# Last layer's output rows: the residual finish of the first two row blocks moved into the side-task queue, with a drain at the end of the kernel

A Trainium2 kernel in Tile, reviewed for correctness before it was run.

## The reference

~~~python
import math
import jax, jax.numpy as jnp
from jax import lax
import numpy as np
D_MODEL = 2048
BATCH = 1
SEQ = 512
DEPTH = 2
HEAD_DIM = 128
RET_HEADS = 6
RET_W = RET_HEADS * HEAD_DIM
RET_CHUNK = 128
DIFF_HEADS = 4
DIFF_QK = HEAD_DIM // 2
DIFF_W = DIFF_HEADS * HEAD_DIM
Q_BLOCK = 128
LRU_W = 768
LRU_BLOCKS = 8
LRU_BW = LRU_W // LRU_BLOCKS
CONV_W = 4
LRU_C = 8.0
D_MIX = RET_W + DIFF_W + LRU_W
SPLIT_SIZES = (RET_W, RET_W, RET_W, RET_W,
               DIFF_W, DIFF_W, DIFF_W, DIFF_W,
               LRU_W, LRU_W)
D_IN = sum(SPLIT_SIZES)
ROPE_THETA = 10000.0
EPS = 1e-6
kernel_name = "hybrid_retention_diffattn_rglru_block"
def rms_norm(x, g=None):
    x32 = x.astype(jnp.float32)
    y = x32 * lax.rsqrt(jnp.mean(x32 * x32, axis=-1, keepdims=True) + EPS)
    if g is not None:
        y = y * g.astype(jnp.float32)
    return y.astype(x.dtype)
def rope(x, positions, inv_freq):
    ang = positions.astype(jnp.float32)[..., None] * inv_freq
    cos = jnp.cos(ang)[:, :, None, :].astype(x.dtype)
    sin = jnp.sin(ang)[:, :, None, :].astype(x.dtype)
    x1, x2 = jnp.split(x, 2, axis=-1)
    return jnp.concatenate([x1 * cos - x2 * sin, x2 * cos + x1 * sin], axis=-1)
def retention(q, k, v, positions):
    B, S, H, D = q.shape
    dt = q.dtype
    inv = 1.0 / (ROPE_THETA ** jnp.linspace(0.0, 1.0, D // 2, dtype=jnp.float32))
    q = rope(q, positions, inv)
    k = rope(k, positions, inv) * (D ** -0.5)
    log_g = jnp.log1p(-jnp.power(2.0, -5.0 - jnp.arange(H, dtype=jnp.float32)))
    C = RET_CHUNK
    N = S // C
    idx = jnp.arange(C, dtype=jnp.float32)
    rel = idx[:, None] - idx[None, :]
    intra_decay = jnp.where(rel[None] >= 0,
                            jnp.exp(jnp.maximum(rel, 0.0)[None] * log_g[:, None, None]),
                            0.0).astype(dt)
    qc = q.reshape(B, N, C, H, D)
    kc = k.reshape(B, N, C, H, D)
    vc = v.reshape(B, N, C, H, D)
    scores = jnp.einsum('bnihd,bnjhd->bnhij', qc, kc) * intra_decay
    o_intra = jnp.einsum('bnhij,bnjhe->bnihe', scores, vc)
    k_w = jnp.exp((C - 1.0 - idx)[:, None] * log_g[None, :]).astype(dt)
    kv = jnp.einsum('bnjhd,bnjhe->nbhde', kc * k_w[:, :, None], vc)
    chunk_decay = jnp.exp(C * log_g)[None, :, None, None].astype(kv.dtype)
    def step(state, kv_n):
        return state * chunk_decay + kv_n, state
    _, s_prev = lax.scan(step, jnp.zeros_like(kv[0]), kv)
    q_w = jnp.exp((idx + 1.0)[:, None] * log_g[None, :]).astype(dt)
    o_cross = jnp.einsum('bnihd,nbhde->bnihe', qc * q_w[:, :, None], s_prev)
    return (o_intra + o_cross).reshape(B, S, H, D)
def diff_attention(q, k, v, positions, lam):
    B, S, H, _, DQ = q.shape
    inv = 1.0 / (ROPE_THETA ** (jnp.arange(0, DQ, 2, dtype=jnp.float32) / DQ))
    q = rope(q.reshape(B, S, H * 2, DQ), positions, inv).reshape(B, S, H, 2, DQ) * (DQ ** -0.5)
    k = rope(k.reshape(B, S, H * 2, DQ), positions, inv).reshape(B, S, H, 2, DQ)
    kpos = jnp.arange(S)
    def block(i):
        qb = lax.dynamic_slice_in_dim(q, i * Q_BLOCK, Q_BLOCK, axis=1)
        s = jnp.einsum('bqhcd,bkhcd->bhcqk', qb, k).astype(jnp.float32)
        qpos = i * Q_BLOCK + jnp.arange(Q_BLOCK)
        s = jnp.where(kpos[None, :] <= qpos[:, None], s, -jnp.inf)
        p = jax.nn.softmax(s, axis=-1)
        w = p[:, :, 0] - lam * p[:, :, 1]
        return jnp.einsum('bhqk,bkhe->bqhe', w.astype(v.dtype), v)
    o = lax.map(block, jnp.arange(S // Q_BLOCK))
    return jnp.transpose(o, (1, 0, 2, 3, 4)).reshape(B, S, H, v.shape[-1])
def rg_lru(x, conv_w, conv_b, wa, ba, wx, bx, lam):
    B, S, W = x.shape
    xp = jnp.pad(x, ((0, 0), (CONV_W - 1, 0), (0, 0)))
    xc = conv_b + xp[:, 0:S] * conv_w[0]
    for j in range(1, CONV_W):
        xc = xc + xp[:, j:j + S] * conv_w[j]
    xb = xc.reshape(B, S, LRU_BLOCKS, LRU_BW)
    r = jax.nn.sigmoid(jnp.einsum('bsnk,nkj->bsnj', xb, wa).reshape(B, S, W) + ba)
    i = jax.nn.sigmoid(jnp.einsum('bsnk,nkj->bsnj', xb, wx).reshape(B, S, W) + bx)
    log_a = (LRU_C * r.astype(jnp.float32)) * jax.nn.log_sigmoid(lam.astype(jnp.float32))
    a = jnp.exp(log_a)
    mult = jnp.sqrt(-jnp.expm1(2.0 * log_a))
    b = mult * (i * xc).astype(jnp.float32)
    def combine(left, right):
        a1, b1 = left
        a2, b2 = right
        return a1 * a2, a2 * b1 + b2
    _, h = lax.associative_scan(combine, (a, b), axis=1)
    return h.astype(x.dtype)
def setup_inputs(seed: int = 0) -> dict:
    key = jax.random.key(seed)
    ks = jax.random.split(key, 20)
    f32 = jnp.float32
    x = jax.random.normal(ks[0], (BATCH, SEQ, D_MODEL), f32)
    positions = jnp.broadcast_to(jnp.arange(SEQ, dtype=jnp.int32), (BATCH, SEQ))
    pre_norm_g = 1.0 + 0.05 * jax.random.normal(ks[1], (DEPTH, D_MODEL), f32)
    w_in = jax.random.normal(ks[2], (DEPTH, D_MODEL, D_IN), f32) * (D_MODEL ** -0.5)
    diff_lambda_q1 = 0.1 * jax.random.normal(ks[3], (DEPTH, DIFF_QK), f32)
    diff_lambda_k1 = 0.1 * jax.random.normal(ks[4], (DEPTH, DIFF_QK), f32)
    diff_lambda_q2 = 0.1 * jax.random.normal(ks[5], (DEPTH, DIFF_QK), f32)
    diff_lambda_k2 = 0.1 * jax.random.normal(ks[6], (DEPTH, DIFF_QK), f32)
    diff_subln_g = 1.0 + 0.05 * jax.random.normal(ks[7], (DEPTH, HEAD_DIM), f32)
    lru_conv_w = jax.random.normal(ks[8], (DEPTH, CONV_W, LRU_W), f32) * (CONV_W ** -0.5)
    lru_conv_b = 0.01 * jax.random.normal(ks[9], (DEPTH, LRU_W), f32)
    lru_wa = jax.random.normal(ks[10], (DEPTH, LRU_BLOCKS, LRU_BW, LRU_BW), f32) * (LRU_BW ** -0.5)
    lru_ba = 0.01 * jax.random.normal(ks[11], (DEPTH, LRU_W), f32)
    lru_wx = jax.random.normal(ks[12], (DEPTH, LRU_BLOCKS, LRU_BW, LRU_BW), f32) * (LRU_BW ** -0.5)
    lru_bx = 0.01 * jax.random.normal(ks[13], (DEPTH, LRU_W), f32)
    u = jax.random.uniform(ks[14], (DEPTH, LRU_W), f32, minval=0.9, maxval=0.999)
    s = u ** (1.0 / LRU_C)
    lru_lambda = jnp.log(s) - jnp.log1p(-s)
    w_out = jax.random.normal(ks[15], (DEPTH, D_MIX, D_MODEL), f32) * (D_MIX ** -0.5)
    post_norm_g = 1.0 + 0.05 * jax.random.normal(ks[16], (DEPTH, D_MODEL), f32)
    return {"x": x, "positions": positions, "pre_norm_g": pre_norm_g, "w_in": w_in,
            "diff_lambda_q1": diff_lambda_q1, "diff_lambda_k1": diff_lambda_k1,
            "diff_lambda_q2": diff_lambda_q2, "diff_lambda_k2": diff_lambda_k2,
            "diff_subln_g": diff_subln_g, "lru_conv_w": lru_conv_w, "lru_conv_b": lru_conv_b,
            "lru_wa": lru_wa, "lru_ba": lru_ba, "lru_wx": lru_wx, "lru_bx": lru_bx,
            "lru_lambda": lru_lambda, "w_out": w_out, "post_norm_g": post_norm_g}
def reference(x, positions, pre_norm_g, w_in, diff_lambda_q1, diff_lambda_k1,
              diff_lambda_q2, diff_lambda_k2, diff_subln_g, lru_conv_w, lru_conv_b,
              lru_wa, lru_ba, lru_wx, lru_bx, lru_lambda, w_out, post_norm_g):
    B, S, _ = x.shape
    split_idx = [int(v) for v in np.cumsum(SPLIT_SIZES)[:-1]]
    for l in range(DEPTH):
        h = rms_norm(x, pre_norm_g[l])
        proj = jnp.einsum('bsd,de->bse', h, w_in[l])
        (rq, rk, rv, rg, dq, dk, dv, dg, lx, lg) = jnp.split(proj, split_idx, axis=-1)
        ro = retention(rq.reshape(B, S, RET_HEADS, HEAD_DIM),
                       rk.reshape(B, S, RET_HEADS, HEAD_DIM),
                       rv.reshape(B, S, RET_HEADS, HEAD_DIM), positions)
        ret_out = rms_norm(ro).reshape(B, S, RET_W) * jax.nn.silu(rg)
        lam_init = 0.8 - 0.6 * math.exp(-0.3 * l)
        lam = (jnp.exp(jnp.sum(diff_lambda_q1[l] * diff_lambda_k1[l]).astype(jnp.float32))
               - jnp.exp(jnp.sum(diff_lambda_q2[l] * diff_lambda_k2[l]).astype(jnp.float32))
               + lam_init)
        do = diff_attention(dq.reshape(B, S, DIFF_HEADS, 2, DIFF_QK),
                            dk.reshape(B, S, DIFF_HEADS, 2, DIFF_QK),
                            dv.reshape(B, S, DIFF_HEADS, HEAD_DIM), positions, lam)
        diff_out = (rms_norm(do, diff_subln_g[l]) * (1.0 - lam_init)).reshape(B, S, DIFF_W) * jax.nn.silu(dg)
        lru_out = rg_lru(lx, lru_conv_w[l], lru_conv_b[l], lru_wa[l], lru_ba[l],
                         lru_wx[l], lru_bx[l], lru_lambda[l]) * jax.nn.silu(lg)
        mixed = jnp.concatenate([ret_out, diff_out, lru_out], axis=-1)
        y = jnp.einsum('bse,ed->bsd', mixed, w_out[l])
        x = x + rms_norm(y, post_norm_g[l])
    return x
_drawn_inputs = setup_inputs
def setup_inputs(seed=0):
    import zlib
    import numpy as np
    out = dict(_drawn_inputs(seed))
    spreads = {}
    factors = {'lru_ba': 49.682, 'lru_bx': 29.224}
    for name, (base, spread) in spreads.items():
        noise = np.random.default_rng([zlib.crc32(name.encode()), seed]).standard_normal(out[name].shape)
        drawn = base * np.exp(spread * noise) if base else spread * noise
        out[name] = __import__('jax').numpy.asarray(drawn.astype(out[name].dtype))
    for name, factor in factors.items():
        out[name] = (out[name] * factor).astype(out[name].dtype)
    return out
~~~

## The kernel before

This version passed the check below.

Parts that the change does not touch are left out, as marked.

~~~python
import math
from collections import deque
from itertools import chain
from contextlib import ExitStack
from fractions import Fraction
import numpy as np
import concourse.bass as bass
import concourse.tile as tile
from concourse import mybir
from concourse._compat import with_exitstack
F32 = mybir.dt.float32
F32R = mybir.dt.float32r
I32 = mybir.dt.int32
BF16 = mybir.dt.bfloat16
AF = mybir.ActivationFunctionType
ALU = mybir.AluOpType
AX = mybir.AxisListType
PSUM = bass.MemoryType.PSUM
DRAM = bass.MemoryType.DRAM
P = 128
DM = 2048
S = 512
DEPTH = 2
NK = DM // P
NT = S // P
D_MIX = 2048
RET_H = 6
DIFF_H = 4
LRU_W = 768
LRU_T = LRU_W // P
BW = 96
EPS = 1e-6
NU = 77
WBUFS = 3
NEXT, ADD, LOAD = 1, 2, 4
NWARM = 9
NPOOL = 4
LEAD, SLEAD, RLEAD, NLEAD = 4, 8, 6, 2
DEFER = 3
HP = 300
XLEAD = {0: 0, 1: 1, 2: 2, 4: 3, 5: 4, 6: 5}
C_RQ, C_RV, C_RG, C_DQ, C_DK, C_DV, C_DG, C_LX = 0, 1536, 2304, 3072, 3584, 4096, 4608, 5120
K_LRU, K_RET, K_DIFF = 0, 6, 12
PP_G, PP_CW, PP_CB, PP_BA, PP_BX, PP_LAM, PP_SUB, PP_SB, PP_N = 0, 16, 40, 46, 52, 58, 64, 65, 69
CP_INV, CP_SGN, CP_KW, CP_KD, CP_G1, CP_G2, CP_N = 0, 1, 2, 8, 14, 20, 26
CM_ID, CM_RET, CM_DIFF, CM_N = 0, 128, 256, 768
_INV_RET = [
# ... lines 48 to 56 left out
_INV_DIFF = [
# ... lines 58 to 62 left out
def _pieces(scale, bits, count):
# ... lines 64 to 66 left out
    for _ in range(count):
        unit /= 2 ** bits
        q = rest // unit * unit
        rest -= q
        out.append(float(q))
    return out
class Pass:
# ... lines 74 to 81 left out
SUM_OF = {S1_T1: 0, S2_T2: 1, S3_T3: 2, S4_B22: 3}
UNITS = [(A11_B11, c) for c in range(4)] + [
    (s, c) for both in ((S1_T1, S3_T3), (S2_T2, S4_B22), (A12_B21, A22_T4)) for c in range(4) for s in both]
@with_exitstack
def tile_hybrid_trunk(ctx, tc, x, xt, pos, ppar, lamqk, w_in, gw, w_out, postg, cp, cm, out):
    nc = tc.nc
    V, A, G, T = nc.vector, nc.scalar, nc.gpsimd, nc.tensor
    ctx.enter_context(tc.manual_schedule(engines={mybir.EngineType.SP}))
    const = ctx.enter_context(tc.tile_pool(name="const", bufs=1))
    up = ctx.enter_context(tc.tile_pool(name="up", bufs=NU))
    wp = ctx.enter_context(tc.tile_pool(name="wp", bufs=WBUFS))
    tp = ctx.enter_context(tc.tile_pool(name="tp", bufs=12))
    pb = ctx.enter_context(tc.tile_pool(name="pb", bufs=4, space=PSUM))
    pm = ctx.enter_context(tc.tile_pool(name="pm", bufs=3, space=PSUM))
    pa = ctx.enter_context(tc.tile_pool(name="pa", bufs=1, space=PSUM))
    dp = ctx.enter_context(tc.tile_pool(name="dp", bufs=1, space=DRAM))
# ... lines 98 to 101 left out
    def U(s, dt=F32):
        return up.tile([P, S], dt, tag="u", name=nm(s))
    def tiny(s, n):
        t = tp.tile([P, 32], F32, tag="tiny", name=nm(s))
        return t[:, :n]
    def SM(s):
        return pm.tile([P, S], F32, tag="sm", name=nm(s))
    x2 = x.rearrange("b s d -> (b s) d")
    out2 = out.rearrange("b s d -> (b s) d")
    xs = dp.tile([S, DM], F32, name="xs")
    cmt = const.tile([P, CM_N], F32, name="cmt")
    cpt = const.tile([P, CP_N], F32, name="cpt")
# ... lines 114 to 116 left out
    for l in range(DEPTH):
        pp.append(const.tile([P, PP_N], F32, name=f"pp{l}"))
    nc.scalar.dma_start(pp[0], ppar[0])
    mhalf = const.tile([P, 8], F32, name="mhalf")
    G.memset(mhalf, -0.5)
    ones = const.tile([P, 1], F32, name="ones")
    G.memset(ones, 1.0)
    A.activation(ones, ones, AF.Identity)
    ones2 = const.tile([P, 1], F32, name="ones2")
# ... lines 126 to 131 left out
    def load_raw(src):
        raw = wp.tile([P, 2, S], F32, tag="raw", name=nm("raw"))
        nc.sync.dma_start(raw, src.rearrange("p (k c) -> p k c", k=2))
        return raw
    def split_tiles():
        return (wp.tile([P, 2, S], F32R, tag="whi", name=nm("whi")),
                wp.tile([P, 2, S], F32R, tag="wlo", name=nm("wlo")))
# ... lines 139 to 141 left out
    def load_chunk(i):
# ... lines 143 to 153 left out
        else:
            src = p.wsrc[0].rearrange("p (k c) -> p k c", k=2)
            raw = wp.tile([P, 2, S], F32, tag="raw", name=nm("raw"))
# ... lines 157 to 163 left out
    def load_unit(i):
        p, (s, c) = chunk_list[i]
        w1, w2 = p.w
        if s == A11_B11:
            src = p.x[c] = [U("wx"), U("wx")]
            for kk in range(2):
                nc.sync.dma_start(src[kk], w1[c][:, kk * S:(kk + 1) * S])
        elif s == S1_T1:
            p.kept[c] = load_raw(w2[c])
        elif s == S2_T2:
            p.kept[c] = load_raw(w2[c + 4])
        elif s == A12_B21:
            p.kept[c] = load_raw(w1[c + 4])
        yield
# ... lines 178 to 196 left out
    def ensure(i):
        for step, more in ((0, 0), (1, 0), (2, 0), (3, 0), (0, NEXT), (1, NEXT), (2, NEXT), (0, ADD), (1, ADD), (0, LOAD)):
            while loaded[step] <= min(i + more, len(chunk_list) - 1):
# ... lines 200 to 204 left out
                loaded[step] += 1
    side = deque()
    def pump(n=1):
        for _ in range(n):
            for g in list(side)[:1]:
                try:
                    next(g)
                except StopIteration:
                    side.remove(g)
    def drain():
        while side:
            pump()
    def until(done):
        while not done():
            assert side
            pump()
    cbase = [0]
    def run_pass(p):
        nb = len(p.banks)
        ps = {b: pb.tile([P, S], F32, tag="big", name=nm("big")) for b in p.banks}
# ... lines 225 to 261 left out
    def run_pair(p, begin, loads):
# ... lines 263 to 304 left out
        for n, (s, c) in enumerate(UNITS):
            if (s, c) in begin:
                task = begin[s, c]()
                if task is not None:
                    side.append(task)
            if s in SUM_OF:
                until(lambda: (SUM_OF[s], c) in p.sums.parts)
            ensure(base + n + 2)
            hi, lo = chunk_tiles.pop(base + n)
            for t in range(2):
                if c == 0:
                    ps[s, t] = pb.tile([P, S], F32, tag="big", name=nm("big"))
# ... lines 317 to 325 left out
            if n in (11, 19, 27):
                side.append({11: join_first, 19: join_right, 27: join_left}[n]())
            if n > 11:
                next(loads)
# ... lines 330 to 372 left out
    cos_r = const.tile([P, S], F32, name="cos_r")
    sin_r = const.tile([P, S], F32, name="sin_r")
    cos_d = const.tile([P, S], F32, name="cos_d")
    sin_d = const.tile([P, S], F32, name="sin_d")
# ... lines 377 to 437 left out
    ssx = const.tile([P, NT, 4], F32, name="ssx")
    ssy = const.tile([P, NT, 4], F32, name="ssy")
    msy = const.tile([P, NT], F32, name="msy")
    rstd = const.tile([P, NT], F32, name="rstd")
    junk = const.tile([P, S], F32, name="junk")
    lamneg = const.tile([P, DEPTH], F32, name="lamneg")
    lruc = const.tile([P, DEPTH, LRU_T], F32, name="lruc")
    subg = const.tile([P, DEPTH], F32, name="subg")
# ... lines 446 to 494 left out
    def layer_rstd(st):
# ... lines 496 to 500 left out
        for tb in range(NT):
            rb = tp.tile([P, P], F32, tag="rb", name=nm("rb"), bufs=2)
# ... lines 503 to 525 left out
    def rope(st, raw, dst, key, kind):
# ... lines 527 to 542 left out
        if st["turned"] == 8:
            del st["cos_d"], st["sin_d"]
        elif st["turned"] == 20:
            del st["cos_r"], st["sin_r"]
        if kind == "ret":
# ... lines 548 to 572 left out
    def evac_rope(st, ps, dst, key, kind):
        raw = U("qk")
        A.copy(raw, ps)
        side.append(rope(st, raw, dst, key, kind))
    def diff_attention(l, st):
        dv = st["dv"]
# ... lines 579 to 581 left out
        def stage_a(i, h):
# ... lines 583 to 589 left out
            for c in range(2):
                ps = SM("sc")
                sc.append(ps)
                blk = slice(i * P, (i + 1) * P)
                qs, ks, kl = st["dqs"][h][c], st["dks"][h][c], st["dks"][h][2 + c]
# ... lines 595 to 601 left out
            for c, sums in ((0, s0s[i]), (1, s1s[i])):
                p = U("pr")
                A.activation(p[:, :n], sc[c][:, :n], AF.Exp, bias=mx[:, c:c + 1], scale=0.125,
                             accum_out=sums[:, h:h + 1])
                prob.append(p)
            cc = tiny("cc", 1)
            V.reciprocal(cc, s1s[i][:, h:h + 1])
# ... lines 609 to 620 left out
        def stage_c(i, h):
            if h == 0:
                accs[i] = pa.tile([P, S], F32, tag="acc", name=nm("acc"))
# ... lines 624 to 627 left out
            if h == DIFF_H - 1:
# ... lines 629 to 631 left out
                A.activation(sq, accs[i], AF.Square)
                ends.append(stage_d(i, o, sq))
        def stage_d(i, o, sq):
            ss = tiny("dss", 4)
# ... lines 636 to 695 left out
    def lru_half(l, st, hf):
        pr = pp[l]
        wts = []
        for g in range(2):
# ... lines 700 to 703 left out
            V.tensor_tensor(lo[:BW, :nw], raw[:BW, :nw], hi[:BW, :nw], op=ALU.subtract)
            wts.append((hi, lo))
        yield
        xc, xh, xl = [], [], []
        x4h, x4l = U("x4h", F32R), U("x4l", F32R)
        for j in range(3):
            t = 3 * hf + j
            lx = st["lx"][t]
            cw = [pr[:, PP_CW + 4 * t + q:PP_CW + 4 * t + q + 1] for q in range(4)]
            c = U("xc")
            V.tensor_scalar(c, lx, cw[3], pr[:, PP_CB + t:PP_CB + t + 1], op0=ALU.mult, op1=ALU.add)
            for q in (2, 1, 0):
                d = 3 - q
                V.scalar_tensor_tensor(c[:, d:], lx[:, :S - d], cw[q], c[:, d:], op0=ALU.mult, op1=ALU.add)
            h = U("xh", F32R)
            A.copy(h, c)
            A.copy(x4h[32 * j:32 * j + 32, :], c[BW:P, :])
            lo = U("xl", F32R)
            V.tensor_tensor(lo[:BW, :], c[:BW, :], h[:BW, :], op=ALU.subtract)
            V.tensor_tensor(x4l[32 * j:32 * j + 32, :], c[BW:P, :], h[BW:P, :], op=ALU.subtract)
            xc.append(c), xh.append(h), xl.append(lo)
            yield
        xh.append(x4h), xl.append(x4l)
        gates = [[U("gt") for _ in range(3)] for _ in range(2)]
        for g in range(2):
            wh, wl = wts[g]
            for b in range(4):
                ps = SM("gate")
                cols = slice(b * BW, (b + 1) * BW)
                for n, (wt, at) in enumerate(((wh, xh[b]), (wh, xl[b]), (wl, xh[b]))):
                    T.matmul(ps[:BW, :], lhsT=wt[:BW, cols], rhs=at[:BW, :], start=(n == 0), stop=(n == 2))
                if b < 3:
                    bcol = (PP_BA, PP_BX)[g] + 3 * hf + b
                    A.activation(gates[g][b][:BW, :], ps[:BW, :], AF.Sigmoid, bias=pr[:BW, bcol:bcol + 1])
                else:
                    bcol = PP_SB + 2 * g + hf
                    for j in range(3):
                        A.activation(gates[g][j][BW:P, :], ps[32 * j:32 * j + 32, :], AF.Sigmoid,
                                     bias=pr[32 * j:32 * j + 32, bcol:bcol + 1])
                yield
        for j in range(3):
            V.tensor_tensor(gates[1][j], gates[1][j], xc[j], op=ALU.mult)
        nms, as_ = [], []
        for j in range(3):
            t = 3 * hf + j
            c = lruc[:, l, t:t + 1]
            a = U("la")
            A.activation(a, gates[0][j], AF.Exp, scale=c)
            th = U("lt")
            A.activation(th, gates[0][j], AF.Tanh, scale=c)
            a2 = gates[0][j]
            V.tensor_tensor(a2, a, a, op=ALU.mult)
            V.scalar_tensor_tensor(a2, a2, 1.0, th, op0=ALU.add, op1=ALU.mult)
            nms.append(a2), as_.append(a)
            yield
        for j in range(3):
            t = 3 * hf + j
            A.activation(nms[j], nms[j], AF.Sqrt, scale=-1.0)
            V.tensor_tensor(nms[j], nms[j], gates[1][j], op=ALU.mult)
            h = U("lh")
            V.tensor_tensor_scan(h, as_[j], nms[j], 0.0, op0=ALU.mult, op1=ALU.add)
            st["lh"][t] = h
            yield
    def evac_lx(st, ps, t):
        o = U("lx")
        V.tensor_tensor(o, ps, st["rsb"], op=ALU.mult)
        st["lx"][t] = o
    def evac_lg(st, ps, t):
        o = U("lg")
        V.tensor_tensor(o, ps, st["rsb"], op=ALU.mult)
        st["lg"][t] = o
    def lru_final(st):
        gate = {}
        def silu(t):
            gate[t] = U("lgs")
            A.activation(gate[t], st["lg"][t], AF.Sigmoid)
            V.tensor_tensor(gate[t], gate[t], st["lg"].pop(t), op=ALU.mult)
        silu(0)
        for t in range(LRU_T):
            if t + 1 < LRU_T:
                silu(t + 1)
            m = st["lh"][t]
            V.tensor_tensor(m, m, gate.pop(t), op=ALU.mult)
            hi, lo = U("mhi", F32R), U("mlo", F32R)
            A.copy(hi, m)
            V.tensor_tensor(lo, m, hi, op=ALU.subtract)
            st["mix"][K_LRU + t] = (hi, lo)
            yield
    def ret_head(l, st, h):
        q, k, v = st["rq"][h], st["rk"][h], st["rv"][h]
        ps = SM("rs")
        for n in range(NT):
            T.matmul(ps[:, n * P:(n + 1) * P], lhsT=k[:, n * P:(n + 1) * P], rhs=q[:, n * P:(n + 1) * P],
                     start=True, stop=True)
        pk = SM("rk")
        for n in range(NT - 1):
            T.transpose(pk[:, n * P:(n + 1) * P], k[:, n * P:(n + 1) * P], ident)
        sT = U("sT")
        V.scalar_tensor_tensor(sT.rearrange("p (n i) -> p n i", n=NT), ps.rearrange("p (n i) -> p n i", n=NT),
                               cpt[:, CP_KW + h:CP_KW + h + 1], mret[:, None, :].to_broadcast([P, NT, P]),
                               op0=ALU.mult, op1=ALU.mult)
        kn = U("kn")
        A.activation(kn[:, :384], pk[:, :384], AF.Identity, scale=cpt[:, CP_KD + h:CP_KD + h + 1])
        yield
        pv = SM("kv")
        for n in range(NT - 1):
            T.matmul(pv[:, n * P:(n + 1) * P], lhsT=kn[:, n * P:(n + 1) * P], rhs=v[:, n * P:(n + 1) * P],
                     start=True, stop=True)
        dec = math.exp(P * math.log1p(-(2.0 ** (-5 - h))))
        sst = U("rst")
        V.tensor_copy(sst[:, :P], pv[:, :P])
        for n in (1, 2):
            V.scalar_tensor_tensor(sst[:, n * P:(n + 1) * P], sst[:, (n - 1) * P:n * P], dec,
                                   pv[:, n * P:(n + 1) * P], op0=ALU.mult, op1=ALU.add)
        yield
        po = SM("ro")
        for n in range(NT):
            T.matmul(po[:, n * P:(n + 1) * P], lhsT=sT[:, n * P:(n + 1) * P], rhs=v[:, n * P:(n + 1) * P],
                     start=True, stop=(n == 0))
            if n:
                T.matmul(po[:, n * P:(n + 1) * P], lhsT=q[:, n * P:(n + 1) * P],
                         rhs=sst[:, (n - 1) * P:n * P], start=False, stop=True)
        sq = U("rsq")
        A.activation(sq, po, AF.Square)
        ss = tiny("rss", 4)
        V.tensor_reduce(ss, sq.rearrange("p (n e) -> p n e", n=NT), op=ALU.add, axis=AX.X)
        V.tensor_scalar(ss, ss, cpt[:, CP_G2 + h:CP_G2 + h + 1], EPS, op0=ALU.mult, op1=ALU.add)
        f = tiny("rf", 4)
        G.tensor_tensor(f, ss, mhalf[:, :4], op=ALU.pow)
        V.tensor_scalar(f, f, cpt[:, CP_G1 + h:CP_G1 + h + 1], None, op0=ALU.mult)
        o = U("ro")
        V.tensor_tensor(o.rearrange("p (n e) -> p n e", n=NT), po.rearrange("p (n e) -> p n e", n=NT),
                        f[:, :, None].to_broadcast([P, NT, P]), op=ALU.mult)
        st["ro"][h] = o
        del st["rq"][h], st["rk"][h], st["rv"][h]
        yield
    def ret_all(l, st, heads):
        for h in heads:
            yield from ret_head(l, st, h)
    def ret_final(st, heads):
        for h in heads:
            o = st["ro"].pop(h)
            V.tensor_tensor(o, o, st["rg"][h], op=ALU.mult)
            ps = SM("rT")
            for tb in range(NT):
                T.transpose(ps[:, tb * P:(tb + 1) * P], o[:, tb * P:(tb + 1) * P], ident)
            hi, lo = U("mhi", F32R), U("mlo", F32R)
            A.copy(hi, ps)
            V.tensor_tensor(lo, ps, hi, op=ALU.subtract)
            m = st["mf"][K_RET + h] = U("mf")
            A.copy(m, ps)
            st["mix"][K_RET + h] = (hi, lo)
            yield
    def evac_rvg(st, items):
        def f(tb, ps):
            gl = [j for j, (kind, h) in enumerate(items) if kind == "g"]
            if gl:
                g0, g1 = gl[0] * P, (gl[-1] + 1) * P
                s = silu_gate(ps[:, g0:g1], tb, g1 - g0, "rgs")
            for j, (kind, h) in enumerate(items):
                d = st["rv" if kind == "v" else "rg"]
                if h not in d:
                    d[h] = U("r" + kind)
                dst = d[h][:, tb * P:(tb + 1) * P]
                src = ps[:, j * P:(j + 1) * P]
                if kind == "v":
                    if j % 2:
                        A.activation(dst, src, AF.Identity, scale=rstd[:, tb:tb + 1])
                    else:
                        V.tensor_scalar(dst, src, rstd[:, tb:tb + 1], None, op0=ALU.mult)
                else:
                    V.scalar_tensor_tensor(dst, src, rstd[:, tb:tb + 1], s[:, j * P - g0:(j + 1) * P - g0],
                                           op0=ALU.mult, op1=ALU.mult)
        return f
    def load_x(l, st):
        src = x2 if l == 0 else xs
        for tb in range(NT):
            for n in range(4):
                t = U("xr")
                nc.sync.dma_start(t, src[tb * P:(tb + 1) * P, n * S:(n + 1) * S])
                st["xr"][tb, n] = t
                yield
    def load_gain(l, st, n):
        st["pg"][n] = U("pg")
        nc.sync.dma_start(st["pg"][n], postg[l, n * S:(n + 1) * S].partition_broadcast(P))
    def squares(st, tbs):
        for t in tbs:
            for q in range(4):
                A.activation(junk, st["y"][t, q], AF.Square, accum_out=ssx[:, t, q:q + 1])
                if q % 2:
                    yield
    def out_y(l, st, n):
        def f(tb, src):
            A.activation(junk, src, AF.Square, accum_out=ssy[:, tb, n:n + 1])
            y = st["y"][tb, n] = U("y") if n in (0, 3) else src
            if n == 3:
                ms = tiny("sy", 1)
                V.scalar_tensor_tensor(ms, ssy[:, tb, 3:4], 1.0 / DM, msy[:, tb:tb + 1], op0=ALU.mult, op1=ALU.add)
                st["ry"][tb] = tiny("ry", 1)
                G.tensor_tensor(st["ry"][tb], ms, mhalf[:, :1], op=ALU.pow)
            V.tensor_tensor(y, src, st["pg"][n], op=ALU.mult)
            if n < 3 and all((tb, m) in st["y"] for m in range(3)):
                ss = tiny("sy", 1)
                V.tensor_reduce(ss, ssy[:, tb, :3], op=ALU.add, axis=AX.X)
                V.tensor_scalar(msy[:, tb:tb + 1], ss, 1.0 / DM, EPS, op0=ALU.mult, op1=ALU.add)
            if n == 3 and l == DEPTH - 1:
                for q in range(4):
                    finish(l, st, tb, q)
            elif n == 3:
                if tb % 2:
                    for q in range(4):
                        for t in (tb - 1, tb):
                            finish(l, st, t, q)
                    side.append(squares(st, (tb - 1, tb)))
        return f
    def finish(l, st, tb, n):
        last = l == DEPTH - 1
        rs, y, xr = st["ry"][tb], st["y"][tb, n], st["xr"].pop((tb, n))
        V.scalar_tensor_tensor(y, y, rs, xr, op0=ALU.mult, op1=ALU.add)
        dst = out2 if last else xs
        eng = nc.sync if last and tb >= 2 else nc.gpsimd
        eng.dma_start(dst[tb * P:(tb + 1) * P, n * S:(n + 1) * S], y)
        if not last:
            hn = st["next"]["h"]
            ps = SM("hT")
            for j in range(4):
                T.transpose(ps[:, j * P:(j + 1) * P], y[:, j * P:(j + 1) * P], ident)
            for j in range(4):
                k = 4 * n + j
                if k not in hn:
                    hn[k] = (U("hhi", F32R), U("hlo", F32R))
                hi, lo = (t[:, tb * P:(tb + 1) * P] for t in hn[k])
                g = pp[l + 1][:, PP_G + k:PP_G + k + 1]
                A.activation(hi, ps[:, j * P:(j + 1) * P], AF.Identity, scale=g)
                V.scalar_tensor_tensor(lo, ps[:, j * P:(j + 1) * P], g, hi, op0=ALU.mult, op1=ALU.subtract)
    def new_state():
        return {k: {} for k in ("h", "dq", "dk", "dqs", "dks", "dv", "dg", "lx", "lg", "lh", "rq", "rk", "rv", "rg", "ro",
                                "mix", "mf", "y", "ry", "xr", "pg")} | {"turned": None}
    states = [new_state() for _ in range(DEPTH)]
    for l in range(DEPTH - 1):
        states[l]["next"] = states[l + 1]
    allk = list(range(NK))
    layer_passes = []
    for l in range(DEPTH):
        st = states[l]
        W = w_in[l]
        tbs = list(range(NT))
        def A_(c0, evac):
            return Pass("A", W[c0 // S], allk, tbs, st["h"], evac)
        def B_(c0, evac, defer=False):
            return Pass("B", W[c0 // S], allk, tbs, st["h"], evac, defer)
        def ev_rq(st, base):
            def f(b, ps):
                i = base + b
                evac_rope(st, ps, st["rq"] if i < 6 else st["rk"], i % 6, "ret")
            return f
        def ev_l(st, base):
            def f(b, ps):
                i = base + b
                if i < 6:
                    evac_lx(st, ps, i)
                else:
                    evac_lg(st, ps, i - 6)
            return f
        seq = [
            (B_(C_DV, evac_dv(st), l > 0), []),
            (A_(C_DQ, lambda b, ps, st=st: evac_rope(st, ps, st["dq"], b, "dq")), []),
            (A_(C_DK, lambda b, ps, st=st: evac_rope(st, ps, st["dk"], b, "dk")),
             [lambda st=st, l=l: diff_attention(l, st)]),
            (A_(C_LX, ev_l(st, 0)), [lambda st=st, l=l: lru_half(l, st, 0)]),
            (A_(C_LX + 512, ev_l(st, 4)), [lambda st=st, l=l: lru_half(l, st, 1)]),
            (A_(C_LX + 1024, ev_l(st, 8)), [lambda st=st: lru_final(st)]),
            (A_(C_RQ, ev_rq(st, 0)), []),
            (A_(C_RQ + 512, ev_rq(st, 4)), []),
            (A_(C_RQ + 1024, ev_rq(st, 8)), []),
            (B_(C_RV, evac_rvg(st, [("v", 0), ("v", 1), ("v", 2), ("v", 3)])),
             [lambda st=st, l=l: ret_all(l, st, range(4))]),
            (B_(C_RV + 512, evac_rvg(st, [("v", 4), ("v", 5), ("g", 0), ("g", 1)])),
             [lambda st=st, l=l: ret_all(l, st, (4, 5))]),
            (B_(C_RV + 1024, evac_rvg(st, [("g", 2), ("g", 3), ("g", 4), ("g", 5)])),
             [lambda st=st: ret_final(st, range(6))]),
            (B_(C_DG, evac_dg(st)), [lambda st=st, l=l: diff_final(l, st)]),
        ]
        WO = w_out[l]
        st["sums"] = Sums(st["mf"], st["mix"])
        seq.append((Pass("B", WO[0], allk, tbs, st["mix"], out_y(l, st, 0)), []))
        seq.append((Pair(WO[1], WO[2], st["mix"], st["sums"], out_y(l, st, 1), out_y(l, st, 2)), []))
        for g in ([0, 1], [2, 3]):
            seq.append((Pass("B", WO[3], allk, g, st["mix"], out_y(l, st, 3)), []))
        layer_passes.append(seq)
        for p, _ in seq:
            passes.append(p)
            for u in UNITS if isinstance(p, Pair) else range(len(p.kts) // 2):
                chunk_list.append((p, u))
    st = states[0]
    xts = {}
    def load_xt(k):
        xts[k] = U("xT")
        nc.sync.dma_start(xts[k], xt[k * P:(k + 1) * P, :])
    def start_h(k):
        hi, lo = U("hhi", F32R), U("hlo", F32R)
        g = pp[0][:, PP_G + k:PP_G + k + 1]
        A.activation(hi, xts[k], AF.Identity, scale=g)
        V.scalar_tensor_tensor(lo, xts[k], g, hi, op0=ALU.mult, op1=ALU.subtract)
        st["h"][k] = (hi, lo)
    def start_norm():
        nc.sync.dma_start(cmt, cm)
        acc = {}
        for k in range(NK):
            j = int(k % NPOOL == 1)
            sq = U("xsq")
            with tc.high_priority(HP):
                A.activation(sq, xts[k], AF.Square)
                if j in acc:
                    (V, G)[j].tensor_tensor(acc[j], acc[j], sq, op=ALU.add)
                else:
                    acc[j] = sq
            if k % 2:
                yield
        yield from lead(NLEAD)
        ps = SM("ssx")
        for tb in range(NT):
            for j in range(2):
                T.matmul(ps[:, tb:tb + 1], lhsT=acc[j][:, tb * P:(tb + 1) * P], rhs=ones,
                         start=(j == 0), stop=(j == 1))
        V.tensor_copy(ssx[:, :, 0], ps[:, :NT])
        V.memset(ssx[:, :, 1:], 0.0)
        yield from layer_rstd(st)
    warm = const.tile([P, S], BF16, name="warm")
    G.memset(warm, 0.0)
    wps = SM("warm")
    for n in range(NWARM):
        T.matmul(wps, lhsT=warm[:, :P], rhs=warm, start=(n == 0), stop=(n == NWARM - 1))
    V.tensor_copy(junk[:, :1], wps[:, :1])
    for k in range(NK):
        if k % 2 == 0 and k // 2 in XLEAD:
            ensure(XLEAD[k // 2])
        if k > 1:
            load_xt(k)
        start_h(k)
    for l in range(DEPTH):
        st = states[l]
        if l == 0:
            side.append(chain(start_norm(), lead(LEAD), tables(), layer_params(0), layer_params(1), ready(), scale_tables(st)))
        else:
            side.append(chain(lead(RLEAD), layer_rstd(st), scale_tables(st)))
        for i, (p, tasks) in enumerate(layer_passes[l]):
            if i == 13:
                drain()
                side.append(st["sums"].all())
            if i in (13, 15):
                load_gain(l, st, 0 if i == 13 else 3)
            if isinstance(p, Pair):
                run_pair(p, {(S1_T1, 1): st["sums"].rest, (S2_T2, 0): lambda l=l, st=st: load_gain(l, st, 1),
                             (S2_T2, 2): lambda l=l, st=st: load_gain(l, st, 2)}, load_x(l, st))
            else:
                run_pass(p)
            for t in tasks:
                side.append(t())
def _constants():
    f32 = np.float32
    idx = np.arange(P, dtype=np.float64)
    lg = np.log1p(-np.power(2.0, -5.0 - np.arange(RET_H)))
    cp = np.zeros((P, CP_N), f32)
    cp[:64, CP_INV] = np.array(_INV_RET, np.uint32).view(f32)
    cp[64:96, CP_INV] = np.array(_INV_DIFF, np.uint32).view(f32)
    cp[96:128, CP_INV] = np.array(_INV_DIFF, np.uint32).view(f32)
    cp[:, CP_SGN] = np.where(np.arange(P) >= 96, -1.0, 1.0)
    sc = P ** -0.5
    cp[:, CP_KW:CP_KW + 6] = np.exp(-(idx[:, None] + 1.0) * lg[None, :]) * sc
    cp[:, CP_KD:CP_KD + 6] = np.exp((P - 1.0 - idx[:, None]) * lg[None, :]) * sc
    cp[:, CP_G1:CP_G1 + 6] = np.exp((idx[:, None] + 1.0) * lg[None, :])
    cp[:, CP_G2:CP_G2 + 6] = np.exp(2.0 * (idx[:, None] + 1.0) * lg[None, :]) / P
    cm = np.zeros((P, CM_N), f32)
    cm[:, CM_ID:CM_ID + P] = np.eye(P)
    i = np.arange(P)
    cm[:, CM_RET:CM_RET + P] = (i[None, :] >= i[:, None])
    cm[:, CM_DIFF + 384:CM_DIFF + 512] = np.where(i[None, :] <= i[:, None], 0.0, -1e30)
    return cp, cm
def _lru_order():
    order = []
    for hf in range(2):
        for j in range(3):
            order += range((4 * hf + j) * BW, (4 * hf + j + 1) * BW)
            order += range((4 * hf + 3) * BW + 32 * j, (4 * hf + 3) * BW + 32 * j + 32)
    return np.array(order)
def _param_block(inp, lru):
    f32 = np.float32
    pp = np.zeros((DEPTH, P, PP_N), f32)
    pp[:, :, PP_G:PP_G + NK] = np.asarray(inp["pre_norm_g"]).reshape(DEPTH, NK, P).transpose(0, 2, 1)
    cw = np.asarray(inp["lru_conv_w"])[:, :, lru].reshape(DEPTH, 4, LRU_T, P)
    pp[:, :, PP_CW:PP_CW + 24] = cw.transpose(0, 3, 2, 1).reshape(DEPTH, P, 24)
    for col, name in ((PP_CB, "lru_conv_b"), (PP_BA, "lru_ba"), (PP_BX, "lru_bx"), (PP_LAM, "lru_lambda")):
        v = np.asarray(inp[name])[:, lru]
        pp[:, :, col:col + LRU_T] = v.reshape(DEPTH, LRU_T, P).transpose(0, 2, 1)
    pp[:, :, PP_SUB] = np.asarray(inp["diff_subln_g"])
    for g, name in enumerate(("lru_ba", "lru_bx")):
        for hf in range(2):
            pp[:, :BW, PP_SB + 2 * g + hf] = np.asarray(inp[name])[:, (4 * hf + 3) * BW:(4 * hf + 4) * BW]
    return pp
def _gate_blocks(inp):
    w = np.stack([np.asarray(inp["lru_wa"]), np.asarray(inp["lru_wx"])], axis=1)
    w = w.reshape(DEPTH, 2, 2, 4, BW, BW)
    return w.transpose(0, 2, 1, 4, 3, 5).reshape(DEPTH, 2, 2, BW, 4 * BW)
def _chunks(w):
    d, r, c = w.shape
    w = w.reshape(d, r // (2 * P), 2, P, c // S, S)
    return w.transpose(0, 4, 1, 3, 2, 5).reshape(d, c // S, r // (2 * P), P, 2 * S)
def kernel(**inputs):
    import concourse.bacc as _bacc
    from concourse.bass_utils import run_bass_kernel_spmd as _run
    cp, cm = _constants()
    lru = _lru_order()
    x = np.asarray(inputs["x"])
    w_in, w_out = np.asarray(inputs["w_in"]), np.asarray(inputs["w_out"])
    cols = np.concatenate([np.arange(C_LX), C_LX + lru, C_LX + LRU_W + lru])
    rows = np.concatenate([D_MIX - LRU_W + lru, np.arange(D_MIX - LRU_W)])
    lam = np.concatenate([np.asarray(inputs[f"diff_lambda_{n}"]) for n in ("q1", "k1", "q2", "k2")], axis=1)
    arrays = {
        "in_x": x,
        "in_xt": x[0].T,
        "in_pos": np.asarray(inputs["positions"]),
        "in_ppar": _param_block(inputs, lru),
        "in_lamqk": lam,
        "in_w_in": _chunks(w_in[:, :, cols]),
        "in_gw": _gate_blocks(inputs),
        "in_w_out": _chunks(w_out[:, rows, :]),
        "in_postg": np.asarray(inputs["post_norm_g"]),
        "in_cp": cp,
        "in_cm": cm,
    }
    arrays = {k: np.ascontiguousarray(v) for k, v in arrays.items()}
    nc = _bacc.Bacc("TRN2", target_bir_lowering=False, num_devices=1)
    args = [nc.dram_tensor(k, v.shape, mybir.dt.from_np(v.dtype), kind="ExternalInput").ap()
            for k, v in arrays.items()]
    args.append(nc.dram_tensor("out_0", (1, S, DM), F32, kind="ExternalOutput").ap())
    with tile.TileContext(nc) as tc:
        tile_hybrid_trunk(tc, *args)
    r = _run(nc, [arrays], core_ids=[0])
    return r.results[0]["out_0"]
~~~

## The change

In the last layer, row blocks 0 and 1 have their final residual add and output DMA emitted inline, in each block's own n == 3 call of `out_y`, before the last projection pass. The change turns that work into a generator, `finish_rows`, which is queued when `tb == 1` and pumped in small steps while the last pass runs. Vector work and output DMAs then spread over the matmuls of row blocks 2 and 3. A `drain()` after the layer loop emits whatever is still queued.

~~~diff
--- before.py
+++ after.py
@@ -906,17 +906,25 @@
                 ss = tiny("sy", 1)
                 V.tensor_reduce(ss, ssy[:, tb, :3], op=ALU.add, axis=AX.X)
                 V.tensor_scalar(msy[:, tb:tb + 1], ss, 1.0 / DM, EPS, op0=ALU.mult, op1=ALU.add)
             if n == 3 and l == DEPTH - 1:
-                for q in range(4):
-                    finish(l, st, tb, q)
+                if tb == 1:
+                    side.append(finish_rows(l, st, (0, 1)))
+                elif tb > 1:
+                    for q in range(4):
+                        finish(l, st, tb, q)
             elif n == 3:
                 if tb % 2:
                     for q in range(4):
                         for t in (tb - 1, tb):
                             finish(l, st, t, q)
                     side.append(squares(st, (tb - 1, tb)))
         return f
+    def finish_rows(l, st, tbs):
+        for q in range(4):
+            for t in tbs:
+                finish(l, st, t, q)
+            yield
     def finish(l, st, tb, n):
         last = l == DEPTH - 1
         rs, y, xr = st["ry"][tb], st["y"][tb, n], st["xr"].pop((tb, n))
         V.scalar_tensor_tensor(y, y, rs, xr, op0=ALU.mult, op1=ALU.add)
@@ -1059,8 +1067,9 @@
             else:
                 run_pass(p)
             for t in tasks:
                 side.append(t())
+    drain()
 def _constants():
     f32 = np.float32
     idx = np.arange(P, dtype=np.float64)
     lg = np.log1p(-np.power(2.0, -5.0 - np.arange(RET_H)))
~~~

## The check

The check is the build for the chip, then a run in the instruction-level simulator with its race detector on. The run must end, and the outputs must be finite and agree with the reference within bounds. The ways it can end:

A. it passes
B. a data race: two accesses to the same memory (SBUF, PSUM or DRAM) that nothing orders, a PSUM bank conflict among them
C. a semaphore race: a wait that different increments can meet, or an increment or clear that is not ordered with a wait and can change what the wait sees
D. deadlock or hang: instructions wait on each other for ever, whether the build finds the cycle, the simulator stops, or the run times out
E. NaN or inf turns up in an output or on the way
F. wrong values: finite, but they differ from the reference by more than the check allows
G. a read of memory that was never written or still holds another tile's data, or an access out of bounds
H. the build refuses the kernel: no space, an operand or instruction that the hardware rules do not allow, or a check of the builder such as low-precision accumulation
I. the chip stops the program with an error

## The review, before the run

**Completeness of the output.** Each of the 16 (row block, column) pieces must be finished exactly once. Blocks 2 and 3 still call `finish(l, st, tb, q)` inline, under `elif tb > 1`. Block 0 does nothing inline, and block 1 queues `finish_rows(l, st, (0, 1))`, which covers q = 0..3 for t = 0 and 1. That is 8 + 8 pieces. If the pumps of the last pass do not exhaust the generator, the new `drain()` does. It sits at function level inside `tile_hybrid_trunk`, so the pools are still open.

**Late lookup of state.** `finish` reads `st["ry"][tb]`, `st["y"][tb, n]` and `st["xr"].pop((tb, n))` when pumped, not when queued. `out_y` sets `y[1, 3]` and `ry[1]` before the append, and block 0 comes earlier in the `[0, 1]` pass. Layer 0 already relies on that order with `(tb - 1, tb)`. No other code pops these `xr` keys. `l` and `st` are passed as arguments, so no loop variable is captured late.

**The join tasks.** Columns 1 and 2 of `y` come from the Pair's side tasks. The old code needed them at the end of the `[0, 1]` pass, or it would have raised KeyError. The queue is FIFO because `pump` takes `list(side)[:1]`, so `finish_rows` also stands behind anything queued earlier.

**Tiny tiles (12 slots).** `ry[0]` and `ry[1]` now live into the last pass. Each n == 3 call makes two tiny tiles (`ms`, `ry`), so four calls make 8. Only 6 follow `ry[0]`, so they fit beside it. The last layer's `finish` allocates none. A wait over slots would need a thirteenth tile.

**The "u" slots (77).** During the last pass the live tiles are 32 mix tiles, 16 `xr`, 14 `y` and one `pg`. The two new `y` tiles of blocks 2 and 3 bring this to 65. Blocks 0 and 1 now hold 16 of these longer, which still fits. The last layer makes no `hhi`/`hlo` tiles, since `if not last` skips them. `load_gain(l, st, 3)` and the `xr` loads are emitted before the deferral starts, so no load on the manually scheduled SP queue waits on a deferred release.

**SP order.** `eng = nc.sync if last and tb >= 2 else nc.gpsimd` sends the deferred rows through GpSimd. The SP stream is the same sequence as before and no load on it waits on a deferred release, so its fixed order cannot close a cycle with the moved work.

**Races and semaphores.** The update `y = y * rs + xr` runs on VectorE, and the DMA that reads `y` follows it in code. Tile derives the order between them, and between GpSimd's `pow` and the read of `ry`. The destinations `dst[tb * P:(tb + 1) * P, n * S:(n + 1) * S]` are disjoint over all 16 pieces. In the last layer, `finish` touches no PSUM.

**The added drain.** It could run leftovers that were never drained before. Queue entries from before step 13 are removed by the `drain()` there. After that come the sums, the joins and `finish_rows`. The joins must have emitted every `y` already, so at most a tail remains. `squares` is queued only in layer 0.

**Numerics.** The same instruction runs on the same operands. Only the order of independent pieces changes, from row-major to column-major over two rows.

**Least trust.** The unseen body of `run_pass` deserves the least, since it decides where pumps fall and whether anything assumes an empty queue. Layer 0 already queues `squares` at the same point of the same callback, so a non-empty queue there is a known case. The final `drain()` makes the number of pumps after the append irrelevant to the result.

Chances: A 94%, B 1%, C 1%, D 1.5%, E 0.3%, F 0.7%, G 0.7%, H 0.7%, I 0.1%.

Forecast: A.

## The result

The version passed the check.

## An earlier try

An earlier version of this change was refused by the build:

~~~text
AssertionError: tensor_scalar on nc.gpsimd: op0=add and op1=pow must each be one of bypass, add, subtract, mult, max, min, is_equal, is_gt, is_ge, is_le, is_lt, the Pool engine's TENSOR_SCALAR op set (neuron-cc: NCC_IXCG966 "Instruction engine check failed (Pool)"; a bit-vector op pair is a Vector-engine-only form there, NCC_IBIR766). not_equal and the bit-vector ops run on nc.vector.tensor_scalar; divide, pow, mod and abs_max on neither engine's tensor_scalar
  line 1059, in tile_hybrid_trunk: run_pass(p)
  line 257, in run_pass: mm(c, b)
  line 243, in mm: p.evac(b, ps[b])
  line 902, in f: G.tensor_scalar(st["ry"][tb], ssy[:, tb, 3:4], msy[:, tb:tb + 1], -0.5, op0=ALU.add, op1=ALU.pow)
~~~

From that version to this one:

~~~diff
--- before.py
+++ after.py
@@ -880,47 +880,56 @@
         for tb in range(NT):
             for n in range(4):
                 t = U("xr")
                 nc.sync.dma_start(t, src[tb * P:(tb + 1) * P, n * S:(n + 1) * S])
                 st["xr"][tb, n] = t
                 yield
     def load_gain(l, st, n):
         st["pg"][n] = U("pg")
         nc.sync.dma_start(st["pg"][n], postg[l, n * S:(n + 1) * S].partition_broadcast(P))
-        A.activation(st["pg"][n], st["pg"][n], AF.Identity, scale=math.sqrt(DM))
     def squares(st, tbs):
         for t in tbs:
             for q in range(4):
                 A.activation(junk, st["y"][t, q], AF.Square, accum_out=ssx[:, t, q:q + 1])
                 if q % 2:
                     yield
     def out_y(l, st, n):
         def f(tb, src):
             A.activation(junk, src, AF.Square, accum_out=ssy[:, tb, n:n + 1])
             y = st["y"][tb, n] = U("y") if n in (0, 3) else src
             if n == 3:
+                ms = tiny("sy", 1)
+                V.scalar_tensor_tensor(ms, ssy[:, tb, 3:4], 1.0 / DM, msy[:, tb:tb + 1], op0=ALU.mult, op1=ALU.add)
                 st["ry"][tb] = tiny("ry", 1)
-                G.tensor_scalar(st["ry"][tb], ssy[:, tb, 3:4], msy[:, tb:tb + 1], -0.5, op0=ALU.add, op1=ALU.pow)
+                G.tensor_tensor(st["ry"][tb], ms, mhalf[:, :1], op=ALU.pow)
             V.tensor_tensor(y, src, st["pg"][n], op=ALU.mult)
             if n < 3 and all((tb, m) in st["y"] for m in range(3)):
                 ss = tiny("sy", 1)
                 V.tensor_reduce(ss, ssy[:, tb, :3], op=ALU.add, axis=AX.X)
-                V.tensor_scalar(msy[:, tb:tb + 1], ss, DM * EPS, None, op0=ALU.add)
+                V.tensor_scalar(msy[:, tb:tb + 1], ss, 1.0 / DM, EPS, op0=ALU.mult, op1=ALU.add)
             if n == 3 and l == DEPTH - 1:
-                for q in range(4):
-                    finish(l, st, tb, q)
+                if tb == 1:
+                    side.append(finish_rows(l, st, (0, 1)))
+                elif tb > 1:
+                    for q in range(4):
+                        finish(l, st, tb, q)
             elif n == 3:
                 if tb % 2:
                     for q in range(4):
                         for t in (tb - 1, tb):
                             finish(l, st, t, q)
                     side.append(squares(st, (tb - 1, tb)))
         return f
+    def finish_rows(l, st, tbs):
+        for q in range(4):
+            for t in tbs:
+                finish(l, st, t, q)
+            yield
     def finish(l, st, tb, n):
         last = l == DEPTH - 1
         rs, y, xr = st["ry"][tb], st["y"][tb, n], st["xr"].pop((tb, n))
         V.scalar_tensor_tensor(y, y, rs, xr, op0=ALU.mult, op1=ALU.add)
         dst = out2 if last else xs
         eng = nc.sync if last and tb >= 2 else nc.gpsimd
         eng.dma_start(dst[tb * P:(tb + 1) * P, n * S:(n + 1) * S], y)
         if not last:
             hn = st["next"]["h"]
@@ -1053,18 +1062,19 @@
             if i in (13, 15):
                 load_gain(l, st, 0 if i == 13 else 3)
             if isinstance(p, Pair):
                 run_pair(p, {(S1_T1, 1): st["sums"].rest, (S2_T2, 0): lambda l=l, st=st: load_gain(l, st, 1),
                              (S2_T2, 2): lambda l=l, st=st: load_gain(l, st, 2)}, load_x(l, st))
             else:
                 run_pass(p)
             for t in tasks:
                 side.append(t())
+    drain()
 def _constants():
     f32 = np.float32
     idx = np.arange(P, dtype=np.float64)
     lg = np.log1p(-np.power(2.0, -5.0 - np.arange(RET_H)))
     cp = np.zeros((P, CP_N), f32)
     cp[:64, CP_INV] = np.array(_INV_RET, np.uint32).view(f32)
     cp[64:96, CP_INV] = np.array(_INV_DIFF, np.uint32).view(f32)
     cp[96:128, CP_INV] = np.array(_INV_DIFF, np.uint32).view(f32)
     cp[:, CP_SGN] = np.where(np.arange(P) >= 96, -1.0, 1.0)
~~~

## Which parts matter

Each of these was run through the same check:

- the change without its part at lines 910 to 911 (from `for q in range(4):`) of the kernel before: passed the check
- the change without its part at lines 1063 to 1063 (from `def _constants():`) of the kernel before: passed the check

## Why

The change moves the last layer's finish of row blocks 0 and 1 to a later place in the code. It adds no instruction and changes no operand, so four things had to stay true.

**Each piece is finished once.** Inline work is now `elif tb > 1`, which covers blocks 2 and 3. `side.append(finish_rows(l, st, (0, 1)))` covers blocks 0 and 1, for q = 0..3. That is 8 + 8 = 16 pieces. Had the tuple been `(1,)`, block 0 would have had no output write (not run).

**The generator must be pumped to its end.** The version without the added `drain()` passed too. All eight deferred pieces were therefore emitted by the pumps that `run_pass` makes after the append, since otherwise parts of rows 0 to 255 would be missing from the output. The drain is a safety net at this schedule and not the reason for the pass. Queuing blocks 2 and 3 the same way without a drain would leave the work queued at `tb == 3` to whatever pumps `run_pass` still makes (not run).

**State must exist and live long enough.** `finish` reads `st["ry"][tb]` and `st["y"][tb, n]` when pumped. Both are set for blocks 0 and 1 before the append, so a later lookup still finds them.

In the `tiny` tag, `ry[0]` needs its slot among 12 until its last read. After it the four n == 3 calls make 6 more tiles. Even if all four `ss` tiles of the n < 3 path also came later, that is 10, and 11 fit beside it. In the `u` tag the printed code gives 32 mix, 16 `xr`, 16 `y` and one `pg`, or 65 of 77.

**The fixed SP order must not wait on moved work.** `eng = nc.sync if last and tb >= 2 else nc.gpsimd` already sent blocks 0 and 1 through GpSimd, so the manually scheduled SP stream keeps its sequence. With those rows on SP, deferring would have moved stores within that fixed order; what follows from that was not run.

The order between instructions comes from Tile's dependency tracking. The in-place update `V.scalar_tensor_tensor(y, y, rs, xr, ...)` follows the `pow` on GpSimd that writes `rs`, and the store that reads `y` follows the update in code. The 16 output slices are disjoint, and the last layer's `finish` touches no PSUM.

The run without the part at lines 910 to 911 keeps the inline finish and leaves `finish_rows` uncalled, with the drain still there. It passed, so the drain alone does no harm.

The earlier try was refused for another reason: `G.tensor_scalar(..., op0=ALU.add, op1=ALU.pow)` uses an op outside the Pool engine's TENSOR_SCALAR set. That version had no `finish_rows`, so the refusal says nothing about the deferral. The version that passed forms `ms` on VectorE and uses `G.tensor_tensor(..., op=ALU.pow)`, which builds. It also drops the `math.sqrt(DM)` scale on the gain and divides the sum of squares by `DM` instead, which is the same formula.

The evidence does not settle how many pumps were left over, nor whether the final `drain()` still found the generator at its last `yield`, with nothing left to emit.

## On a chip

The deferred stores go out on the GpSimd queue. The Trainium skill's DMA page says a GpSimd-issued DMA is software-generated, and its SBUF page says descriptor writing stalls while VectorE runs in a 2-port mode, so their timing on a chip is open. Nothing shown compares the GpSimd `pow` with its result on a chip.

## The review in hindsight

The forecast was right. The step that decided it was the count of 16 pieces, together with the point that the deferred lookups only move later than the writes they need. The SP paragraph closed the most serious deadlock path with the `eng` line.

One count was not shown to be complete. The review wrote "Only 6 follow `ry[0]`", counting only the tiles of the n == 3 calls. The n < 3 path of `out_y` also makes `ss = tiny("sy", 1)`, once per row block, and side tasks may emit some of these later. Adding all four gives 10, which still fits, so the conclusion stands but the number was not shown to be a bound.

The closing claim that the final `drain()` makes the number of pumps irrelevant is sound by the code for the pumps after the append. The run without the drain shows that the pumps after the append were enough in any case.

## What to carry to other kernels

When inline work becomes a queued generator, count the pieces on both paths and check that something exhausts the queue after the last producer. Then check that the tag has enough slots while every tile it reads is held until the later read, counting all tiles of that tag from every caller. See also which queue issues the moved DMAs, above all when one queue has a fixed order. An op that is legal in one instruction form on an engine need not be legal in another: `pow` on GpSimd built as `tensor_tensor` and was refused as `tensor_scalar`.
